# A change to a kernel

A Trainium2 kernel in raw Bass. Each change is traced through the code before it is run; then its result is given, and at the end why.

## The inputs

From the reference program:

~~~python
D_MODEL = 1024
BATCH = 1
SEQ = 512
DEPTH = 2
GRID_W = 64
CTX_LEN = 256
N_MIXERS = 2
N_FNET_LAYERS = (DEPTH + 1) // 2
N_RWKV_LAYERS = DEPTH // 2
N_VRES_LAYERS = N_RWKV_LAYERS - 1
FNET_GROUPS = 4
FNET_GROUP_DIM = D_MODEL // FNET_GROUPS
HEAD_SIZE = 64
N_HEADS = D_MODEL // HEAD_SIZE
D_DECAY_LORA = 64
D_AAA_LORA = 64
D_MV_LORA = 32
D_GATE_LORA = 128
N_DIRS = 2
N_EXPERTS = 16
D_EXPERT = 1024
CAPACITY_FACTOR = 2
NORM_EPS = 1e-6
LNX_EPS = 64e-5
HEAD_DIM = 64
N_GROUP_HEADS = 4
GROUP_WIDTH = N_GROUP_HEADS * HEAD_DIM
MIX_WIDTH = 4 * GROUP_WIDTH
MLA_Q_RANK = 256
MLA_KV_RANK = 128
MLA_NOPE = 64
MLA_ROPE = 32
MLA_V = 64
SWA_KV_HEADS = 2
SWA_WINDOW = 128
IDX_HEADS = 8
IDX_DIM = 32
DSA_TOPK = 256
FOX_HEADS = 4
D_FF = 4 * D_MODEL
ROPE_THETA = 10000.0
Q_BLOCK = 128
EPS = 1e-6
IN_WIDTH = sum(IN_SPLITS)
_drawn_inputs = setup_inputs
def setup_inputs(seed=0):
    out = dict(first_inputs(seed))
    for name, value in second_inputs(seed + 1).items():
        if name != "x":
            out[name + "_2"] = value
    return out
def setup_inputs(seed=0):
    import zlib
    import numpy as np
    out = dict(_drawn_inputs(seed))
    spreads = {}
    factors = {'ada_b': 3.033,
     'fnet_bo': 7.535,
     'rw_w1': 3.38,
     'rw_w2': 3.361,
     'rw_lnx_b': 8.0,
     'mla_q_norm_2': 8.0,
     'mla_kv_norm_2': 5.794,
     'swa_sinks_2': 8.0,
     'fox_b_f_2': 3.88}
    for name, (base, spread) in spreads.items():
        noise = np.random.default_rng([zlib.crc32(name.encode()), seed]).standard_normal(out[name].shape)
        drawn = base * np.exp(spread * noise) if base else spread * noise
        out[name] = __import__('jax').numpy.asarray(drawn.astype(out[name].dtype))
    for name, factor in factors.items():
        out[name] = (out[name] * factor).astype(out[name].dtype)
    return out
~~~

## The kernel

This version passes the check below. Parts that the changes do not touch are left out, as marked.

~~~python
import concourse.bass as bass
from concourse import mybir
from contextlib import ExitStack, contextmanager
import math
import numpy as np
D = 1024
KT = D // 128
NX, NC = 512, 256
NE = 16
CAPX, CAPC = 2 * NX // NE, 2 * NC // NE
FILL = CAPX + CAPC
HALF = 512
RING = 3
ADA_SLABS, FNET_SLABS, EXPERT_SLABS, RWKV_SLABS, LAYER_SLABS = 24, 4, 6, 10, 24
SLABS = ADA_SLABS + FNET_SLABS + 2 * NE * EXPERT_SLABS + RWKV_SLABS + 2 * LAYER_SLABS
WORK = 24 * 1024 + 256
LORA_SLAB = ADA_SLABS + FNET_SLABS + NE * EXPERT_SLABS + 7
CH, GC = 64, 4
NCH, NCX = (NX + NC) // CH, NX // CH
HEADS = 4
TOPK = 128
NEG = -1e30
F_TILES = 18
TM_W = 652
VEC = {}
# ... lines 26 to 30 left out
NVEC = _n
# ... lines 32 to 46 left out
PER = {
# ... lines 48 to 54 left out
    def __init__(self):
        self.n = 0
        self.loops = []
    def at(self, more=0):
        v = self.n + more
        for i, per in self.loops:
            v = i * per + v
        return v
def place_in(order, name):
    return order.index(name) + 1
class Side:
    def __init__(self, eng, K):
        self.eng, self.K = eng, K
        self.t = {k: Tally() for k in ("slab", "filled", "fed", "asked", "answered", "afilled", "masked", "weighted", "normalised")}
        self.bank, self.abank, self.width = 0, 0, 8
    def add(self, name):
        self.t[name].n += 1
        return 1
    def next(self, name):
        self.t[name].n += 1
        return self.t[name].at()
    def first_bank(self):
        self.bank = 0
        return self.t["filled"].at()
    def reuses(self):
        return self.bank >= self.width
    def reused(self):
        return self.t["filled"].at(1 - self.width)
    def next_bank(self):
        self.bank += 1
        return self.K.banks[(self.bank - 1) % self.width]
    def split_banks(self):
        self.bank, self.abank, self.width = 0, 0, 4
    def next_act_bank(self):
        self.abank += 1
        return self.K.banks[4 + (self.abank - 1) % 4]
    def act_reuses(self):
        return self.abank >= 4
    def act_reused(self):
        return self.t["afilled"].at(-3)
    def mask_value(self, i, no):
        return i * PER["pair"]["masked"] + no
    def group(self, order, name):
        i, per = self.pair
        return i * per[order] + (self.K.first[order] + place_in(self.K.orders[order], name))
    def slot(self):
        return self.t["slab"].n % RING
    def landed(self):
        turn = self.t["slab"]
        v = 16 * (turn.n // RING + 1)
        for i, per in turn.loops:
            v = i * (16 * per // RING) + v
        return v
    def next_slab(self):
        self.t["slab"].n += 1
        return self.K.ring[(self.t["slab"].n - 1) % RING]
    @contextmanager
    def loop(self, name, turns):
        first = {k: t.n for k, t in self.t.items()}
        with self.eng.Fori(0, turns) as i:
            for k, t in self.t.items():
                t.loops.append((i, PER[name].get(k, 0)))
            yield i
            for k, t in self.t.items():
                t.loops.pop()
                got = t.n - first[k]
                if got and got != PER[name].get(k, 0):
                    self.K.wrong.add((name, k, got))
                if got:
                    t.n = first[k] + PER[name].get(k, 0) * turns
def build(nc, slabs_d, vecs_d, tabs1_d, tabs2_d, aux_d, x_d, ctx_d, out_d, spill_d):
    f32 = mybir.dt.float32
    ALU = mybir.AluOpType
    ACT = mybir.ActivationFunctionType
    AX = mybir.AxisListType.X
    stack = ExitStack()
    with stack:
        def sb(name, shape):
            return stack.enter_context(nc.sbuf_tensor(name, shape, f32))
        def sem(name):
            return stack.enter_context(nc.semaphore(name))
# ... lines 136 to 142 left out
        work = sb("work", [128, WORK])
        ksum_t = sb("ksum_t", [128, NX])
        P = [stack.enter_context(nc.psum_tensor(f"bank{i}", [128, 512], f32)) for i in range(8)]
        slab_loaded = [sem(f"slab_loaded{s}") for s in range(RING)]
        filled_act, drained_act, masked, spilled, pe_steps, weighted, normalised = (sem(n) for n in ("filled_act", "drained_act", "masked", "spilled", "pe_steps", "weighted", "normalised"))
        slab_used, filled, drained, fed, mix_used = (sem(n) for n in ("slab_used", "filled", "drained", "fed", "mix_used"))
        asked, answered, tables_loaded, aux_loaded, stored = (sem(n) for n in ("asked", "answered", "tables_loaded", "aux_loaded", "stored"))
# ... lines 150 to 153 left out
        def vec(name):
            return vecs[:, VEC[name][0]:VEC[name][1]]
        def tab(name):
            return tabs1[:, TAB1[name][0]:TAB1[name][1]]
        def cut(whole, at, *shape):
            n = math.prod(shape)
            v = whole[:, at:at + n]
            if len(shape) == 2:
                v = v.rearrange("p (a b) -> p a b", a=shape[0])
            if len(shape) == 3:
                v = v.rearrange("p (a b c) -> p a b c", a=shape[0], b=shape[1])
            return v
        def flat(t):
            return t[:, :, :].rearrange("p a b -> p (a b)")
        ident, ones, headones = tab("ident"), tab("ones"), tab("headones")
        levels = tab("level").rearrange("p (d l c) -> p d l c", d=2, l=6)
        strict = tab("strict").rearrange("p (d c) -> p d c", d=2)
        incl = tab("incl").rearrange("p (d c) -> p d c", d=2)
        norm_g = vec("norm_g").rearrange("p (l j k) -> p l j k", l=2, j=2)
        mixes = vec("mix").rearrange("p (j k) -> p j k", j=6)
# ... lines 174 to 181 left out
        AB = cut(work, 0, 6, 4 * 512)
        htok = cut(work, 0, 6, D)
        o = 6 * D
        aff_wide, o = cut(work, o, 6, NE + 2), o + 6 * (NE + 2)
        stok, o = cut(work, o, 6, NE + 2), o + 6 * (NE + 2)
        aff = aff_wide[:, :, 0:NE]
        amax, o = cut(work, o, 6), o + 6
        affe, o = cut(work, o, 2, 6), o + 12
        affT, o = cut(work, o, 768), o + 768
        left, o = cut(work, o, 768), o + 768
        slot, o = cut(work, o, 768), o + 768
        top8, o = cut(work, o, 8), o + 8
        pickx, o = [cut(work, o + j * 4 * CAPX, 4, CAPX) for j in range(2)], o + 8 * CAPX
        pickc, o = [cut(work, o + j * 2 * CAPC, 2, CAPC) for j in range(2)], o + 4 * CAPC
        eselx, o = cut(work, o, 2 * CAPX), o + 2 * CAPX
        eselc, o = cut(work, o, 2 * CAPC), o + 2 * CAPC
        xsT, o = [cut(work, o + j * KT * 96, KT, 96) for j in range(2)], o + 2 * KT * 96
        hid, o = [cut(work, o + j * KT * 96, KT, 96) for j in range(2)], o + 2 * KT * 96
        gact, o = cut(work, o, 4, 96), o + 4 * 96
        putx, o = cut(work, o, NX), o + NX
        putc, o = cut(work, o, NC), o + NC
        gate, o = cut(work, o, 2), o + 2
        ysx, o = cut(work, o, D), o + D
        ysc, o = cut(work, o, D), o + D
        ones768, o = cut(work, o, 768), o + 768
        Rx, o = cut(work, 0, KT, NX), KT * NX
# ... lines 208 to 217 left out
        NT, MT, QB, QK, BK, AM = ([] for _ in range(6))
# ... lines 219 to 239 left out
        XX = [z.rearrange("p (x c n) -> p x c n", x=2, c=NCH) for z in (rxf[:, 0:1536], scaled[0])]
        X, XT = ([z[:, j, :, :] for z in XX] for j in range(2))
        T = MT
        NL = [rxf[:, 1536 + j * 768:1536 + (j + 1) * 768].rearrange("p (c n) -> p c n", c=NCH) for j in range(2)]
        WU = [z.rearrange("p (c n) -> p c n", c=NCH) for z in (rxf[:, 1536:3072], scaled[1])]
# ... lines 245 to 248 left out
        Z = [Zs[:, d * CH:(d + 1) * CH] for d in range(2)]
# ... lines 250 to 259 left out
        def tab2(name):
            return tabs2[:, TAB2[name][0]:TAB2[name][1]]
# ... lines 262 to 272 left out
        ring_in = flat(ring[(SLABS - 2 * LAYER_SLABS + 5) % RING])
        SS, PTs = ([z, cut(ring_in, j * HEADS * NX, HEADS, NX)] for j, z in enumerate((S, PT)))
        score, rest, keep = Fm[:, 0, :], Fm[:, 1, :], Fm[:, 2, :]
        cumk = rcf.rearrange("p (h n) -> p h n", h=HEADS)
# ... lines 277 to 280 left out
        mx, mxn, sums, esink = ([hcf[:, at + 4 * j:at + 4 * j + 4] for at in (1344, 1920)] for j in range(4))
# ... lines 282 to 284 left out
        OT = hx
        def heads(v):
            out = []
            for h in range(HEADS):
                r, r32 = 64 * (h % 2), 32 * h
                rows, rows32 = slice(r, r + 64), slice(r32, r32 + 32)
                if v == "mla":
                    out.append(([(QN, h // 2, KN, h // 2, rows), (QR, None, Fm, 16, rows32)],
                                (VA, 128 * (h // 2)), h // 2, rows))
                elif v == "swa":
                    out.append(([(Fm, 3 + h // 2, Fm, 5, rows)], (VT, 0), 2 + h // 2, rows))
                elif v == "dsa":
                    out.append(([(Fm, 6 + h // 2, Fm, 8 + h // 2, rows)], (VT, 128 + 128 * (h // 2)), 4 + h // 2, rows))
                else:
                    out.append(([(Fm, 12 + h // 2, Fm, 14 + h // 2, rows)], (VT, 384 + 128 * (h // 2)), 6 + h // 2, rows))
            return out
        SCALE = {"mla": 96 ** -0.5, "swa": 64 ** -0.5, "dsa": 64 ** -0.5, "fox": 64 ** -0.5}
        VARIANTS = ("mla", "swa", "dsa", "fox")
        ROPED = [(Fm, 3, 64), (Fm, 4, 64), (Fm, 5, 64), (Fm, 6, 64), (Fm, 7, 64), (Fm, 8, 64), (Fm, 9, 64),
                 (QR, None, 32), (Fm, 10, 32), (Fm, 11, 32), (Fm, 16, 32), (Fm, 17, 32)]
        def tile(t, j):
            return t if j is None else t[:, j, :]
        def span(v, i):
            return (128 * max(0, i - 1) if v == "swa" else 0), 128 * (i + 1)
        ATTENTION = [(v, i) for v in VARIANTS for i in range(4)]
        CHAIN = [tuple(range(NCH)), (3, 2, 1, 0) + tuple(range(NCH - 1, 3, -1))]
        BATCHES = [slice(GC * b, GC * b + GC) for b in range(3)]
        def gathers(ctx):
            return (range(0, 4), range(4, KT)) if ctx else (range(0, KT),)
        UNITS = [(d_, bi_, b_) for d_ in range(2) for bi_, b_ in enumerate(BATCHES)]
        PAIR_DVE = [("sum", 0), ("sum", 1)] + [("vt", b_) for b_ in range(3)]
        PAIR_DVE += [(n_, d_, b_) for d_, b_, _ in UNITS for n_ in ("NT", "MT")]
        PAIR_DVE += [("X0", d_, b_) for d_, b_, _ in UNITS]
        PAIR_DVE += [("XX", d_, l_, b_) for l_ in range(1, 6) for d_, b_, _ in UNITS]
        PAIR_DVE += [(n_, d_, b_) for d_, b_, _ in UNITS for n_ in ("AR", "Bc", "Y0") if b_ or n_ != "Y0"]
        PAIR_ACT = [("pre", d_, j_) for d_ in range(2) for j_ in range(4)]
        PAIR_ACT += [(n_, d_, b_) for d_, b_, _ in UNITS for n_ in ("BK", "At")]
        PAIR_ACT += [("MV", d_, b_) for d_, b_, _ in UNITS]
        PAIR_ACT += [("T", d_, l_, b_) for l_ in range(1, 6) for d_, b_, _ in UNITS]
        PAIR_ACT += [("WU", d_, b_) for d_, b_, _ in UNITS]
        def mask_no(d, l, b):
            return 6 * l + 3 * d + b + 1
        W_MIX = [(1, "w", 1, 1), (4, "a", 1, 1), (5, "g", 1, 1), (0, "r", 4, 2), (2, "k", 4, 2), (3, "v", 4, 2)]
# ... lines 328 to 345 left out
        def _(pe):
            me = Side(pe, K)
            t = me.t
            def mm(out, lhsT, rhs, k, n):
                return pe.matmul(out, lhsT, rhs, start=(k == 0), stop=(k == n - 1))
            def square_sums(parts):
                pe.wait_ge(fed, me.next("fed"))
                pe.wait_ge(drained, me.first_bank())
                for sq, n, w in parts:
                    if me.reuses():
                        pe.wait_ge(drained, me.reused())
                    b = me.next_bank()
                    for k in range(n):
                        m = mm(b[:, 0:w], ones, sq[:, k, 0:w], k, n)
                    m.then_inc(filled, me.add("filled"))
            def transposed(parts):
                if me.reuses():
                    pe.wait_ge(drained, me.reused())
                b = me.next_bank()
                for in_, rows, at in parts:
                    m = pe.transpose(b[0:in_.shape[1], at:at + rows], in_, ident[0:rows, 0:rows])
                m.then_inc(filled, me.add("filled"))
            def dense(src, segs, then=None):
                pe.wait_ge(slab_loaded[me.slot()], me.landed())
                w = me.next_slab()
                for j in range(4):
                    for h, n in segs:
                        if me.reuses():
                            pe.wait_ge(drained, me.reused())
                        b = me.next_bank()
                        for k in range(KT):
                            m = mm(b[:, 0:n], w[:, k, j * 128:(j + 1) * 128], h[:, k, :], k, KT)
                        m.then_inc(filled, me.add("filled"))
                pe.drain().then_inc(slab_used, 1)
            pe.wait_ge(tables_loaded, 64)
            pe.wait_ge(answered, 1)
            def ada_slab(n):
                pe.wait_ge(slab_loaded[me.slot()], me.landed())
                w = me.next_slab()
                for k in range(KT):
                    m = mm(P[n][0:2, :], cs[:, k, :], w[:, k, :], k, KT)
                m.then_inc(filled, me.add("filled"))
                pe.drain().then_inc(slab_used, 1)
# ... lines 389 to 402 left out
            pe.wait_ge(drained, me.first_bank())
            pe.wait_ge(slab_loaded[me.slot()], me.landed())
            w = me.next_slab()
            wf = w[:, :, :].rearrange("p a b -> p (a b)")
# ... lines 407 to 416 left out
            pe.wait_ge(drained, me.first_bank())
            pe.wait_ge(slab_loaded[me.slot()], me.landed())
            wx = me.next_slab()
            for f in range(KT):
                g, half = f // 2, f % 2
                for seg, tiles in ((0, range(0, 4)), (1, range(4, 6))):
# ... lines 423 to 426 left out
                    for part in range(2):
                        for j, tt in enumerate(tiles):
                            at = g * 512 + part * 256 + half * 128
                            if seg == 0:
                                rhs, wdt = wx[:, part * 4 + j, :], NX
                            else:
                                rhs, wdt = wf[:, 1024 + (part * 2 + j) * 256:1024 + (part * 2 + j + 1) * 256], NC
                            m = mm(b[:, 0:wdt], AB[:, tt, at:at + 128], rhs, n, 2 * len(tiles))
                            n += 1
                    m.then_inc(filled, me.add("filled"))
# ... lines 437 to 441 left out
            def moe(l, ctx):
                tiles = 6 if ctx else 4
                S_ = CAPX + CAPC if ctx else CAPX
                W = NX + NC * ctx
# ... lines 446 to 448 left out
                def htile(k, tt):
                    return hx[:, k, tt * 128:(tt + 1) * 128] if tt < 4 else hc[:, k, (tt - 4) * 128:(tt - 3) * 128]
# ... lines 451 to 457 left out
                for tt in range(tiles):
                    for half in range(2):
                        transposed([(htile(4 * half + j, tt), 128, 128 * j) for j in range(4)])
                pe.wait_ge(fed, me.next("fed"))
                transposed([(aff[:, tt, :], 128, 128 * tt) for tt in range(4)])
# ... lines 463 to 468 left out
                for tt in range(tiles):
                    m = pe.transpose(b[:, tt * NE:(tt + 1) * NE], slot[0:NE, tt * 128:(tt + 1) * 128], ident[0:NE, 0:NE])
                m.then_inc(filled, me.add("filled"))
                pe.wait_ge(fed, me.next("fed"))
                pe.wait_ge(drained, me.first_bank())
                def bank():
                    pe.wait_ge(drained, me.reused())
                    return me.next_bank()
                def slab():
                    pe.wait_ge(slab_loaded[me.slot()], me.landed())
                    return me.next_slab()
                with me.loop("expert_ctx" if ctx else "expert", NE // 2):
                    for j in range(2):
                        for fs in gathers(ctx):
                            b = bank()
                            for q, f in enumerate(fs):
                                cols = slice(f * 128, (f + 1) * 128)
                                for tt in range(4):
                                    m = mm(b[:, q * S_:q * S_ + CAPX], htok[:, tt, cols], pickx[j][:, tt, :], tt, 4)
                                if ctx:
                                    for tt in range(2):
                                        m = mm(b[:, q * S_ + CAPX:(q + 1) * S_], htok[:, 4 + tt, cols], pickc[j][:, tt, :], tt, 2)
                            m.then_inc(filled, me.add("filled"))
                    b = bank()
                    for j in range(2):
                        for tt in range(4):
                            m = mm(b[0:CAPX, j:j + 1], pickx[j][:, tt, :], affe[:, j, tt:tt + 1], tt, 4)
                    m.then_inc(filled, me.add("filled"))
                    if ctx:
                        b = bank()
                        for j in range(2):
                            for tt in range(2):
                                m = mm(b[CAPX:S_, j:j + 1], pickc[j][:, tt, :], affe[:, j, 4 + tt:5 + tt], tt, 2)
                        m.then_inc(filled, me.add("filled"))
                    mm(bank()[:, 0:NX], eselx[0:NE, :], slot[0:NE, 0:NX], 0, 1).then_inc(filled, me.add("filled"))
                    if ctx:
                        mm(bank()[0:2 * CAPC, 0:NC], eselc[0:NE, :], slot[0:NE, NX:W], 0, 1).then_inc(filled, me.add("filled"))
                    for j in range(2):
                        pe.wait_ge(fed, me.next("fed"))
                        for _ in range(4):
                            w = slab()
                            b = bank()
                            for m4 in range(4):
                                for k in range(KT):
                                    m = mm(b[:, m4 * FILL:(m4 + 1) * FILL], w[:, k, m4 * 128:(m4 + 1) * 128], xsT[j][:, k, :], k, KT)
                            m.then_inc(filled, me.add("filled"))
                            pe.drain().then_inc(slab_used, 1)
                    me.add("fed")
                    for half in range(2):
                        for j in range(2):
                            if half == 0:
                                pe.wait_ge(fed, me.next("fed"))
                            w = slab()
                            b = bank()
                            for k in range(KT):
                                m = mm(b[0:S_, :], hid[j][:, k, 0:S_], w[:, k, :], k, KT)
                            m.then_inc(filled, me.add("filled"))
                            pe.drain().then_inc(slab_used, 1)
                    for half in range(2):
                        pe.wait_ge(fed, me.next("fed"))
                        for f in range(4 * half, 4 * half + 4):
                            mm(bank()[:, :], ysx[:, f * 128:(f + 1) * 128], putx, 0, 1).then_inc(filled, me.add("filled"))
                            if ctx and f % 2:
                                b = bank()
                                for q in range(2):
                                    m = mm(b[:, q * NC:(q + 1) * NC], ysc[0:2 * CAPC, (f - 1 + q) * 128:(f + q) * 128], putc[0:2 * CAPC, :], 0, 1)
                                m.then_inc(filled, me.add("filled"))
                pe.wait_ge(drained, me.first_bank())
            moe(0, True)
            square_sums([(sqx, KT, NX), (sqc, KT, NC)])
            pe.wait_ge(slab_loaded[me.slot()], me.landed())
            lora = me.next_slab()
            for j, what, mt, ns in W_MIX:
                segs = [(256, NX)] if what in "rg" else [(256, NX), (0, NC)]
                for half in range(ns):
                    if what in "wag":
                        w, first = lora, 128 * "wag".index(what)
                    else:
                        pe.wait_ge(slab_loaded[me.slot()], me.landed())
                        w, first = me.next_slab(), 0
                    pe.wait_ge(drained, me.first_bank())
                    banks = {(m4, at): me.next_bank() for m4 in range(mt) for at, _ in segs}
                    for k in range(KT):
# ... lines 552 to 558 left out
                        if k < KT - 1:
                            m.then_inc(mix_used, 1)
                    if what not in "wav":
                        pe.drain().then_inc(slab_used, 1)
            pe.wait_ge(slab_loaded[me.slot()], me.landed())
            me.next_slab()
            K.first = {"dve": t["filled"].n, "act": t["afilled"].n}
            K.orders = {"dve": PAIR_DVE, "act": PAIR_ACT}
            two = (slice(0, 64), slice(64, 128))
            def heads2(out, lhsT, rhs, k=0, n=1):
                for r in two:
                    m = pe.matmul(out[r], lhsT[r], rhs[r], start=(k == 0), stop=(k == n - 1))
                return m
            def turn2(out, in_):
                lower, upper = two
                pe.transpose(out[lower], in_[lower], eye2[lower])
                return pe.matmul(out[upper], in_[upper], eye2[upper], start=True, stop=True)
            with me.loop("pair", KT) as i:
# ... lines 577 to 591 left out
                for d in range(2):
                    rows = two[d]
                    for lhsT, rhs in ((w2p, HW), (a2p, HA)):
                        for a, n in ((0, NC), (NC, NX)):
                            if me.act_reuses():
                                pe.wait_ge(drained_act, me.act_reused())
                            mm(me.next_act_bank()[:, 0:n], lhsT[rows, :], rhs[rows, a:a + n], 0, 1).then_inc(filled_act, me.add("afilled"))
                for d in range(2):
                    pe.wait_ge(fed, me.next("fed"))
# ... lines 601 to 728 left out
            with me.loop("layer", 2):
# ... lines 730 to 732 left out
                for sl in range(5):
                    pe.wait_ge(slab_loaded[me.slot()], me.landed())
                    w = me.next_slab()
                    for j in range(4 if sl < 4 else 2):
# ... lines 737 to 742 left out
                    if sl < 4:
                        pe.drain().then_inc(slab_used, 1)
                pe.wait_ge(slab_loaded[me.slot()], me.landed())
                w5 = me.next_slab()
                for ww, c0, n in ((w, 256, 256), (w5, 0, TM_W - 256)):
# ... lines 748 to 790 left out
                    mm(b[:, :], tab2(f"rot{d}"), tile(tl, j), 0, 1).then_inc(filled, me.add("filled"))
# ... lines 792 to 803 left out
                def scores(v, i):
                    k0, k1 = span(v, i)
                    q = slice(128 * i, 128 * i + 128)
                    if v == "dsa" and i > 0:
                        for h in range(8):
                            rows = slice(32 * (h % 4), 32 * (h % 4) + 32)
                            pe.wait_ge(drained, me.reused())
                            mm(me.next_bank()[:, 0:k1], Fm[rows, 10 + h // 4, q], Fm[rows, 17, 0:k1], 0, 1).then_inc(filled, me.add("filled"))
                    for parts, _, _, _ in heads(v):
                        for qt, qj, kt_, kj, rows in parts:
                            if me.reuses():
                                pe.wait_ge(drained, me.reused())
                            b = me.next_bank()
                            mm(b[:, 0:k1 - k0], tile(qt, qj)[rows, q], tile(kt_, kj)[rows, k0:k1], 0, 1).then_inc(filled, me.add("filled"))
                scores(*ATTENTION[0])
                scores(*ATTENTION[1])
# ... lines 820 to 850 left out
                pe.wait_ge(drained, me.first_bank())
                for half in range(2):
                    banks = [me.next_bank() for _ in range(4)]
                    for kg in range(4):
                        pe.wait_ge(slab_loaded[me.slot()], me.landed())
                        w = me.next_slab()
                        for j in range(4):
# ... lines 858 to 864 left out
        def _(act):
            me = Side(act, K)
            t = me.t
            def root(x):
                act.wait_ge(asked, me.next("asked"))
                act.activation(x, x, ACT.Sqrt)
                act.drain().then_inc(answered, me.add("answered"))
# ... lines 872 to 875 left out
            def moe(l, ctx):
                tiles = 6 if ctx else 4
                S_ = CAPX + CAPC if ctx else CAPX
                root(rstd[:, 0:NX + NC * ctx])
                act.wait_ge(asked, me.next("asked"))
                act.activation(aff[:, 0:tiles, :], aff[:, 0:tiles, :], ACT.Exp)
                act.drain().then_inc(answered, me.add("answered"))
                me.first_bank()
                with me.loop("expert_ctx" if ctx else "expert", NE // 2):
                    me.bank += 2 * len(gathers(ctx)) + (4 if ctx else 2)
                    for _ in range(4):
                        b, _ = me.next_bank(), me.next_bank()
                        act.wait_ge(asked, me.next("asked"))
                        act.activation(gact[:, :, 0:S_], b[:, 0:4 * FILL].rearrange("p (a b) -> p a b", a=4)[:, :, 0:S_], ACT.Silu)
                        act.drain().then_inc(answered, me.add("answered"))
            moe(0, True)
            root(rstd)
            act.wait_ge(asked, me.next("asked"))
            act.dma_start(spill_d, rxf).then_inc(spilled, 16)
# ... lines 895 to 959 left out
                def exponentials(u):
                    v, i = ATTENTION[u]
                    n = span(v, i)[1] - span(v, i)[0]
                    act.wait_ge(asked, me.next("asked"))
                    for h in range(HEADS):
                        act.activation(SS[u % 2][:, h, 0:n], SS[u % 2][:, h, 0:n], ACT.Exp, bias=mxn[u % 2][:, h:h + 1], accum_out=sums[u % 2][:, h:h + 1])
                    if v == "swa":
                        act.activation(esink[u % 2], esink[u % 2], ACT.Exp)
                    act.drain().then_inc(answered, me.add("answered"))
# ... lines 969 to 985 left out
        def _(v):
            me = Side(v, K)
            t = me.t
            def pass_on():
                v.memset(cell, 0.0)
            def tt(out, a, b, op):
                v.tensor_tensor(out, a, b, op)
            def ts(out, a, s1, op0, s2=None, op1=None):
                if op1 is None:
                    v.tensor_scalar(out, a, s1, None, op0)
                else:
                    v.tensor_scalar(out, a, s1, s2, op0, op1)
            def stt(out, a, s, b, op0, op1):
                v.scalar_tensor_tensor(out, a, s, b, op0, op1)
            def bc(x, *shape):
                return x.to_broadcast(list(shape))
            def inverse_roots(parts, root, eps):
                at = 0
                for w, n in parts:
                    v.wait_ge(filled, me.next("filled"))
                    b = me.next_bank()
                    ts(root[:, at:at + w], b[:, 0:w], 1.0 / n, ALU.mult, eps, ALU.add)
                    v.drain().then_inc(drained, 1)
                    at += w
                v.drain().then_inc(asked, me.add("asked"))
                v.wait_ge(answered, me.next("answered"))
                v.reciprocal(root[:, 0:at], root[:, 0:at])
                v.drain()
# ... lines 1014 to 1031 left out
            def modulated(l, which):
                return lambda k, j: (mod[:, l, 3 * which + 1, k, j:j + 1], mod[:, l, 3 * which, k, j:j + 1])
# ... lines 1034 to 1085 left out
            def moe(l, ctx):
                tiles = 6 if ctx else 4
                S_ = CAPX + CAPC if ctx else CAPX
                W = NX + NC * ctx
# ... lines 1090 to 1106 left out
                v.drain()
                tt(af, af, bc(am.unsqueeze(2), 128, tiles, NE), ALU.mult)
                v.drain().then_inc(fed, me.add("fed"))
                for tile_ in range(tiles):
                    for half in range(2):
                        v.wait_ge(filled, me.next("filled"))
                        b = me.next_bank()
                        v.tensor_copy(htok[:, tile_, half * 512:(half + 1) * 512], b[:, :])
                        v.drain().then_inc(drained, 1)
                v.wait_ge(filled, me.next("filled"))
# ... lines 1117 to 1125 left out
                v.tensor_copy(left[0:NE, 0:W], affT[0:NE, 0:W])
                for a, n, cap, first in ((0, NX, CAPX, 0.0), (NX, NC, CAPC, float(CAPX)))[:1 + ctx]:
                    part = left[0:NE, a:a + n]
                    for _ in range(cap // 8):
# ... lines 1130 to 1133 left out
                v.drain()
                ts(left[0:NE, 0:W], left[0:NE, 0:W], -1.0, ALU.is_equal)
                v.drain()
                for a, n, first in ((0, NX, 0.0), (NX, NC, float(CAPX)))[:1 + ctx]:
                    v.tensor_tensor_scan(slot[0:NE, a:a + n], ones768[0:NE, a:a + n], left[0:NE, a:a + n], first, ALU.mult, ALU.add)
                v.drain()
                tt(slot[0:NE, 0:W], slot[0:NE, 0:W], left[0:NE, 0:W], ALU.mult)
                v.drain()
                ts(slot[0:NE, 0:W], slot[0:NE, 0:W], -1.0, ALU.add)
                v.drain().then_inc(fed, me.add("fed"))
                v.wait_ge(filled, me.next("filled"))
                b = me.next_bank()
                v.tensor_copy(stok[:, 0:tiles, 0:NE], b[:, 0:tiles * NE].rearrange("p (t e) -> p t e", e=NE))
                v.drain().then_inc(drained, 1)
                v.memset(aff_wide[:, :, NE:NE + 2], 0.0)
                v.memset(stok[:, :, NE:NE + 2], -1.0)
                v.drain()
                def picks(first):
                    for j in range(2):
                        tt(pickx[j][:, :, :], bc(tab("iota_row")[:, 0:CAPX].unsqueeze(1), 128, 4, CAPX),
                           bc(stok[:, 0:4, bass.ds(first + j, 1)], 128, 4, CAPX), ALU.is_equal)
                        if ctx:
                            tt(pickc[j][:, :, :], bc(tab("iota_row")[:, CAPX:CAPX + CAPC].unsqueeze(1), 128, 2, CAPC),
                               bc(stok[:, 4:6, bass.ds(first + j, 1)], 128, 2, CAPC), ALU.is_equal)
                            v.tensor_copy(eselc[0:NE, j * CAPC:(j + 1) * CAPC], bc(ident[0:NE, bass.ds(first + j, 1)], NE, CAPC))
                        v.tensor_copy(eselx[0:NE, j * CAPX:(j + 1) * CAPX], bc(ident[0:NE, bass.ds(first + j, 1)], NE, CAPX))
                        v.tensor_copy(affe[:, j, 0:tiles].unsqueeze(2), aff_wide[:, 0:tiles, bass.ds(first + j, 1)])
                    v.drain().then_inc(fed, me.add("fed"))
                if not ctx:
                    for j in range(2):
                        v.memset(xsT[j][:, :, CAPX:FILL], 0.0)
                picks(0)
                me.first_bank()
                with me.loop("expert_ctx" if ctx else "expert", NE // 2) as e:
                    for j in range(2):
                        for fs in gathers(ctx):
                            v.wait_ge(filled, me.next("filled"))
                            b = me.next_bank()
                            v.tensor_copy(xsT[j][:, fs[0]:fs[-1] + 1, 0:S_], b[:, 0:len(fs) * S_].rearrange("p (a b) -> p a b", a=len(fs)))
                            v.drain().then_inc(drained, 1)
                        v.drain().then_inc(fed, me.add("fed"))
                    v.wait_ge(filled, me.next("filled"))
                    v.tensor_copy(gate[0:CAPX, :], me.next_bank()[0:CAPX, 0:2])
                    v.drain().then_inc(drained, 1)
                    if ctx:
                        v.wait_ge(filled, me.next("filled"))
                        v.tensor_copy(gate[CAPX:S_, :], me.next_bank()[CAPX:S_, 0:2])
                        v.drain().then_inc(drained, 1)
                    v.wait_ge(filled, me.next("filled"))
                    ts(putx, me.next_bank()[:, 0:NX], tab("iota_col")[:, 0:1], ALU.is_equal)
                    v.drain().then_inc(drained, 1)
                    if ctx:
                        v.wait_ge(filled, me.next("filled"))
                        ts(putc[0:2 * CAPC, :], me.next_bank()[0:2 * CAPC, 0:NC], tab("iota_col")[0:2 * CAPC, 1:2], ALU.is_equal)
                        v.drain().then_inc(drained, 1)
                    picks(e * 2 + 2)
                    for j in range(2):
                        for half in range(2):
                            v.wait_ge(filled, me.next("filled"))
                            me.next_bank()
                            v.wait_ge(filled, me.next("filled"))
                            bu = me.next_bank()
                            pass_on()
                            v.drain().then_inc(asked, me.add("asked"))
                            v.wait_ge(answered, me.next("answered"))
                            tt(hid[j][:, 4 * half:4 * half + 4, 0:S_], gact[:, :, 0:S_], bu[:, 0:4 * FILL].rearrange("p (a b) -> p a b", a=4)[:, :, 0:S_], ALU.mult)
                            v.drain().then_inc(drained, 2)
                        v.drain().then_inc(fed, me.add("fed"))
                    for half in range(2):
                        cols = slice(half * 512, (half + 1) * 512)
                        for j in range(2):
                            v.wait_ge(filled, me.next("filled"))
                            b = me.next_bank()
                            ts(ysx[j * CAPX:(j + 1) * CAPX, cols], b[0:CAPX, :], gate[0:CAPX, j:j + 1], ALU.mult)
                            if ctx:
                                ts(ysc[j * CAPC:(j + 1) * CAPC, cols], b[CAPX:S_, :], gate[CAPX:S_, j:j + 1], ALU.mult)
                            v.drain().then_inc(drained, 1)
                        v.drain().then_inc(fed, me.add("fed"))
                    for f in range(KT):
                        v.wait_ge(filled, me.next("filled"))
                        b = me.next_bank()
                        stt(resx[:, f, :], b[:, :], mod[:, l, 5, f, 0:1], resx[:, f, :], ALU.mult, ALU.add)
                        v.drain().then_inc(drained, 1)
                        if ctx and f % 2:
                            v.wait_ge(filled, me.next("filled"))
# ... lines 1219 to 1228 left out
            def shifted(k):
                g = hxg[:, k, :, :]
                src, dst, edge = [
                    ((slice(None), slice(0, 63)), (slice(None), slice(1, 64)), (slice(None), slice(0, 1))),
                    ((slice(None), slice(1, 64)), (slice(None), slice(0, 63)), (slice(None), slice(63, 64))),
                    ((slice(0, 7), slice(None)), (slice(1, 8), slice(None)), (slice(0, 1), slice(None))),
                    ((slice(1, 8), slice(None)), (slice(0, 7), slice(None)), (slice(7, 8), slice(None)))][k // 2]
                tt(dxg[:, dst[0], dst[1]], g[:, src[0], src[1]], g[:, dst[0], dst[1]], ALU.subtract)
                ts(dxg[:, edge[0], edge[1]], g[:, edge[0], edge[1]], -1.0, ALU.mult)
                c = hc[:, k, :]
                s, d, e = ((slice(0, NC - 1), slice(1, NC), slice(0, 1)) if k < KT // 2 else
                           (slice(1, NC), slice(0, NC - 1), slice(NC - 1, NC)))
                tt(dc[:, d], c[:, s], c[:, d], ALU.subtract)
                ts(dc[:, e], c[:, e], -1.0, ALU.mult)
            stream = 0
            v.drain().then_inc(asked, me.add("asked"))
            for j, what, mt, ns in W_MIX:
                for half in range(ns):
                    me.first_bank()
                    for k in range(KT):
# ... lines 1249 to 1476 left out
            with me.loop("layer", 2) as l:
# ... lines 1478 to 1544 left out
                def weights(u):
                    v.wait_ge(answered, me.next("answered"))
                    if ATTENTION[u][0] == "swa":
                        tt(sums[u % 2], sums[u % 2], esink[u % 2], ALU.add)
                        v.drain()
                    v.reciprocal(sums[u % 2], sums[u % 2])
                    v.drain().then_inc(weighted, 1)
                def logits(u):
                    va, i = ATTENTION[u]
                    S = SS[u % 2]
# ... lines 1555 to 1699 left out
        half = d // 2
# ... lines 1701 to 1720 left out
    def seq(T):
        m = np.arange(T)
        a = 2 * np.pi * (np.outer(m, m) % T) / T
        r = 1.0 / math.sqrt(T * 256)
        both = np.stack([np.cos(a) * r, -np.sin(a) * r])
        return both.reshape(2, T // 128, 128, T).transpose(2, 0, 1, 3).reshape(128, -1)
# ... lines 1727 to 1730 left out
def lay_out(i):
# ... lines 1732 to 1736 left out
    def add(w):
        nonlocal n
        k, cols = w.shape
        for c in range(0, cols, 512):
            part = w[:, c:c + 512]
            slabs[n].reshape(128, 8, 512)[:, 0:k // 128, 0:part.shape[1]] = part.reshape(k // 128, 128, -1).transpose(1, 0, 2)
            n += 1
    def moe(l):
        for e in range(0, NE, 2):
            for j in range(2):
                for h in range(2):
                    add(g["moe_wg"][l, e + j][:, 512 * h:512 * h + 512])
                    add(g["moe_wu"][l, e + j][:, 512 * h:512 * h + 512])
            for h in range(2):
                for j in range(2):
                    add(g["moe_wd"][l, e + j][:, 512 * h:512 * h + 512])
# ... lines 1753 to 1769 left out
    cols = [np.arange(e - s, e) for s, e in zip(sizes, ends)]
    (acq, ackv, akr, bq, bk, bv, cq, ck, cv, cqi, cki, cw, dq, dk, dv, df) = cols
    swap = np.concatenate([np.arange(64 * h, 64 * h + 64) for h in (0, 2, 1, 3)])
    order = np.concatenate([acq, ackv, bq[swap], bk, cq, ck, cqi, dq, dk, np.tile(akr, 4), np.tile(cki, 4), bv, cv, dv, cw, df])
# ... lines 1774 to 1788 left out
    def tiles(v):
        return v.reshape(-1, 128).T
    def rows(v):
        return np.broadcast_to(v.reshape(1, -1), (128, v.size))
    parts = {
# ... lines 1794 to 1807 left out
def kernel(**inputs):
# ... lines 1809 to 1814 left out
    args = [nc.dram_tensor(name, a.shape, _mybir.dt.from_np(a.dtype), kind="ExternalInput").ap() for name, a in arrays.items()]
    out = nc.dram_tensor("outT", (D, NX), _mybir.dt.float32, kind="ExternalOutput").ap()
    spill = nc.dram_tensor("spill", (128, KT * NX), _mybir.dt.float32, kind="Internal").ap()
# ... lines 1818 to 1821 left out
~~~

## The check

Each version is built for the chip and then run in the instruction-level simulator with its race detector on. The run must end, and the outputs must be finite and agree with the reference within bounds. A version can fail by a data race, a semaphore race, a deadlock, NaN or inf, wrong values, a read of memory that it has not written, or a refusal by the build. The simulator fills memory that was never written with NaN and refuses most reads of bytes that still belong to an earlier tile.

## Change 1, to the kernel above

~~~diff
--- before.py
+++ after.py
@@ -191,8 +191,10 @@
         left, o = cut(work, o, 768), o + 768
         slot, o = cut(work, o, 768), o + 768
         top8, o = cut(work, o, 8), o + 8
-        pickx, o = [cut(work, o + j * 4 * CAPX, 4, CAPX) for j in range(2)], o + 8 * CAPX
-        pickc, o = [cut(work, o + j * 2 * CAPC, 2, CAPC) for j in range(2)], o + 4 * CAPC
+        pickx, o = cut(work, o, 4, 2 * CAPX), o + 8 * CAPX
+        pickc, o = cut(work, o, 2, 2 * CAPC), o + 4 * CAPC
+        xtok, o = cut(work, o, D), o + D
+        ctok, o = cut(work, o, D // 2), o + D // 2
         eselx, o = cut(work, o, 2 * CAPX), o + 2 * CAPX
         eselc, o = cut(work, o, 2 * CAPC), o + 2 * CAPC
         xsT, o = [cut(work, o + j * KT * 96, KT, 96) for j in range(2)], o + 2 * KT * 96
@@ -309,8 +311,6 @@
         ATTENTION = [(v, i) for v in VARIANTS for i in range(4)]
         CHAIN = [tuple(range(NCH)), (3, 2, 1, 0) + tuple(range(NCH - 1, 3, -1))]
         BATCHES = [slice(GC * b, GC * b + GC) for b in range(3)]
-        def gathers(ctx):
-            return (range(0, 4), range(4, KT)) if ctx else (range(0, KT),)
         UNITS = [(d_, bi_, b_) for d_ in range(2) for bi_, b_ in enumerate(BATCHES)]
         PAIR_DVE = [("sum", 0), ("sum", 1)] + [("vt", b_) for b_ in range(3)]
         PAIR_DVE += [(n_, d_, b_) for d_, b_, _ in UNITS for n_ in ("NT", "MT")]
@@ -478,33 +478,44 @@
                     pe.wait_ge(slab_loaded[me.slot()], me.landed())
                     return me.next_slab()
                 with me.loop("expert_ctx" if ctx else "expert", NE // 2):
-                    for j in range(2):
-                        for fs in gathers(ctx):
-                            b = bank()
-                            for q, f in enumerate(fs):
-                                cols = slice(f * 128, (f + 1) * 128)
-                                for tt in range(4):
-                                    m = mm(b[:, q * S_:q * S_ + CAPX], htok[:, tt, cols], pickx[j][:, tt, :], tt, 4)
-                                if ctx:
-                                    for tt in range(2):
-                                        m = mm(b[:, q * S_ + CAPX:(q + 1) * S_], htok[:, 4 + tt, cols], pickc[j][:, tt, :], tt, 2)
-                            m.then_inc(filled, me.add("filled"))
+                    for half in range(2):
+                        b = bank()
+                        for tt in range(4):
+                            m = mm(b[:, :], pickx[:, tt, :], htok[:, tt, half * 512:(half + 1) * 512], tt, 4)
+                        m.then_inc(filled, me.add("filled"))
+                    if ctx:
+                        b = bank()
+                        for half in range(2):
+                            for tt in range(2):
+                                m = mm(b[half * 64:half * 64 + 64, :], pickc[:, tt, :], htok[:, 4 + tt, half * 512:(half + 1) * 512], tt, 2)
+                        m.then_inc(filled, me.add("filled"))
                     b = bank()
                     for j in range(2):
                         for tt in range(4):
-                            m = mm(b[0:CAPX, j:j + 1], pickx[j][:, tt, :], affe[:, j, tt:tt + 1], tt, 4)
+                            out = b[0:CAPX, j:j + 1] if ctx else b[j * CAPX:(j + 1) * CAPX, 0:1]
+                            m = mm(out, pickx[:, tt, j * CAPX:(j + 1) * CAPX], affe[:, j, tt:tt + 1], tt, 4)
+                        if ctx:
+                            for tt in range(2):
+                                m = mm(b[CAPX:S_, j:j + 1], pickc[:, tt, j * CAPC:(j + 1) * CAPC], affe[:, j, 4 + tt:5 + tt], tt, 2)
+                    if ctx:
+                        m = mm(b[0:2 * CAPC, NC:2 * NC], eselc[0:NE, :], slot[0:NE, NX:W], 0, 1)
                     m.then_inc(filled, me.add("filled"))
+                    mm(bank()[:, 0:NX], eselx[0:NE, :], slot[0:NE, 0:NX], 0, 1).then_inc(filled, me.add("filled"))
+                    pe.wait_ge(fed, me.next("fed"))
+                    for half in range(2):
+                        b = bank()
+                        for q in range(4):
+                            m = pe.transpose(b[:, q * 128:(q + 1) * 128], xtok[:, half * 512 + q * 128:half * 512 + (q + 1) * 128], ident)
+                        m.then_inc(filled, me.add("filled"))
                     if ctx:
                         b = bank()
-                        for j in range(2):
-                            for tt in range(2):
-                                m = mm(b[CAPX:S_, j:j + 1], pickc[j][:, tt, :], affe[:, j, 4 + tt:5 + tt], tt, 2)
+                        pe.sem_inc(pe_steps)
+                        for f in range(KT):
+                            rows = slice(f // 4 * 64, f // 4 * 64 + 64)
+                            m = pe.transpose(b[:, f * 64:(f + 1) * 64], ctok[rows, f % 4 * 128:(f % 4 + 1) * 128], ident[rows, rows])
                         m.then_inc(filled, me.add("filled"))
-                    mm(bank()[:, 0:NX], eselx[0:NE, :], slot[0:NE, 0:NX], 0, 1).then_inc(filled, me.add("filled"))
-                    if ctx:
-                        mm(bank()[0:2 * CAPC, 0:NC], eselc[0:NE, :], slot[0:NE, NX:W], 0, 1).then_inc(filled, me.add("filled"))
+                    pe.wait_ge(fed, me.next("fed"))
                     for j in range(2):
-                        pe.wait_ge(fed, me.next("fed"))
                         for _ in range(4):
                             w = slab()
                             b = bank()
@@ -519,10 +530,13 @@
                             if half == 0:
                                 pe.wait_ge(fed, me.next("fed"))
                             w = slab()
-                            b = bank()
+                            if ctx or j == 0:
+                                b = bank()
+                            rows = slice(0, S_) if ctx else slice(j * CAPX, (j + 1) * CAPX)
                             for k in range(KT):
-                                m = mm(b[0:S_, :], hid[j][:, k, 0:S_], w[:, k, :], k, KT)
-                            m.then_inc(filled, me.add("filled"))
+                                m = mm(b[rows, :], hid[j][:, k, 0:S_], w[:, k, :], k, KT)
+                            if ctx or j:
+                                m.then_inc(filled, me.add("filled"))
                             pe.drain().then_inc(slab_used, 1)
                     for half in range(2):
                         pe.wait_ge(fed, me.next("fed"))
@@ -882,7 +896,7 @@
                 act.drain().then_inc(answered, me.add("answered"))
                 me.first_bank()
                 with me.loop("expert_ctx" if ctx else "expert", NE // 2):
-                    me.bank += 2 * len(gathers(ctx)) + (4 if ctx else 2)
+                    me.bank += 8 if ctx else 6
                     for _ in range(4):
                         b, _ = me.next_bank(), me.next_bank()
                         act.wait_ge(asked, me.next("asked"))
@@ -1150,10 +1164,10 @@
                 v.drain()
                 def picks(first):
                     for j in range(2):
-                        tt(pickx[j][:, :, :], bc(tab("iota_row")[:, 0:CAPX].unsqueeze(1), 128, 4, CAPX),
+                        tt(pickx[:, :, j * CAPX:(j + 1) * CAPX], bc(tab("iota_row")[:, 0:CAPX].unsqueeze(1), 128, 4, CAPX),
                            bc(stok[:, 0:4, bass.ds(first + j, 1)], 128, 4, CAPX), ALU.is_equal)
                         if ctx:
-                            tt(pickc[j][:, :, :], bc(tab("iota_row")[:, CAPX:CAPX + CAPC].unsqueeze(1), 128, 2, CAPC),
+                            tt(pickc[:, :, j * CAPC:(j + 1) * CAPC], bc(tab("iota_row")[:, CAPX:CAPX + CAPC].unsqueeze(1), 128, 2, CAPC),
                                bc(stok[:, 4:6, bass.ds(first + j, 1)], 128, 2, CAPC), ALU.is_equal)
                             v.tensor_copy(eselc[0:NE, j * CAPC:(j + 1) * CAPC], bc(ident[0:NE, bass.ds(first + j, 1)], NE, CAPC))
                         v.tensor_copy(eselx[0:NE, j * CAPX:(j + 1) * CAPX], bc(ident[0:NE, bass.ds(first + j, 1)], NE, CAPX))
@@ -1165,27 +1179,39 @@
                 picks(0)
                 me.first_bank()
                 with me.loop("expert_ctx" if ctx else "expert", NE // 2) as e:
-                    for j in range(2):
-                        for fs in gathers(ctx):
-                            v.wait_ge(filled, me.next("filled"))
-                            b = me.next_bank()
-                            v.tensor_copy(xsT[j][:, fs[0]:fs[-1] + 1, 0:S_], b[:, 0:len(fs) * S_].rearrange("p (a b) -> p a b", a=len(fs)))
-                            v.drain().then_inc(drained, 1)
-                        v.drain().then_inc(fed, me.add("fed"))
-                    v.wait_ge(filled, me.next("filled"))
-                    v.tensor_copy(gate[0:CAPX, :], me.next_bank()[0:CAPX, 0:2])
-                    v.drain().then_inc(drained, 1)
+                    for half in range(2):
+                        v.wait_ge(filled, me.next("filled"))
+                        v.tensor_copy(xtok[:, half * 512:(half + 1) * 512], me.next_bank()[:, :])
+                        v.drain().then_inc(drained, 1)
                     if ctx:
                         v.wait_ge(filled, me.next("filled"))
-                        v.tensor_copy(gate[CAPX:S_, :], me.next_bank()[CAPX:S_, 0:2])
+                        v.tensor_copy(ctok, me.next_bank()[:, :])
                         v.drain().then_inc(drained, 1)
+                    v.drain().then_inc(fed, me.add("fed"))
+                    v.wait_ge(filled, me.next("filled"))
+                    b = me.next_bank()
+                    if ctx:
+                        v.tensor_copy(gate[0:S_, :], b[0:S_, 0:2])
+                        ts(putc[0:2 * CAPC, :], b[0:2 * CAPC, NC:2 * NC], tab("iota_col")[0:2 * CAPC, 1:2], ALU.is_equal)
+                    else:
+                        v.tensor_copy(gate[:, 0:1], b[:, 0:1])
+                    v.drain().then_inc(drained, 1)
                     v.wait_ge(filled, me.next("filled"))
                     ts(putx, me.next_bank()[:, 0:NX], tab("iota_col")[:, 0:1], ALU.is_equal)
                     v.drain().then_inc(drained, 1)
+                    for half in range(2):
+                        v.wait_ge(filled, me.next("filled"))
+                        b = me.next_bank()[:, :].rearrange("p (f s) -> p f s", f=4)
+                        for j in range(2):
+                            v.tensor_copy(xsT[j][:, 4 * half:4 * half + 4, 0:CAPX], b[:, :, j * CAPX:(j + 1) * CAPX])
+                        v.drain().then_inc(drained, 1)
                     if ctx:
                         v.wait_ge(filled, me.next("filled"))
-                        ts(putc[0:2 * CAPC, :], me.next_bank()[0:2 * CAPC, 0:NC], tab("iota_col")[0:2 * CAPC, 1:2], ALU.is_equal)
+                        b = me.next_bank()[:, :].rearrange("p (f s) -> p f s", f=KT)
+                        for j in range(2):
+                            v.tensor_copy(xsT[j][:, :, CAPX:S_], b[:, :, j * CAPC:(j + 1) * CAPC])
                         v.drain().then_inc(drained, 1)
+                    v.drain().then_inc(fed, me.add("fed"))
                     picks(e * 2 + 2)
                     for j in range(2):
                         for half in range(2):
@@ -1201,12 +1227,15 @@
                         v.drain().then_inc(fed, me.add("fed"))
                     for half in range(2):
                         cols = slice(half * 512, (half + 1) * 512)
-                        for j in range(2):
+                        if not ctx:
+                            v.wait_ge(filled, me.next("filled"))
+                            ts(ysx[:, cols], me.next_bank()[:, :], gate[:, 0:1], ALU.mult)
+                            v.drain().then_inc(drained, 1)
+                        for j in range(2 * ctx):
                             v.wait_ge(filled, me.next("filled"))
                             b = me.next_bank()
                             ts(ysx[j * CAPX:(j + 1) * CAPX, cols], b[0:CAPX, :], gate[0:CAPX, j:j + 1], ALU.mult)
-                            if ctx:
-                                ts(ysc[j * CAPC:(j + 1) * CAPC, cols], b[CAPX:S_, :], gate[CAPX:S_, j:j + 1], ALU.mult)
+                            ts(ysc[j * CAPC:(j + 1) * CAPC, cols], b[CAPX:S_, :], gate[CAPX:S_, j:j + 1], ALU.mult)
                             v.drain().then_inc(drained, 1)
                         v.drain().then_inc(fed, me.add("fed"))
                     for f in range(KT):
~~~

### Trace

1. The diff, hunk by hunk.
   - Layout: `pickx` and `pickc` become one tensor each of the same total size. `xtok` (1024 columns) and `ctok` (512) are added, and later offsets move by 1536.
   - `gathers` is removed.
   - PE loop head: gathers are now token-major. The gate, context gate and `eselc` products share a bank when `ctx`. Transposes of `xtok` and `ctok` follow, with `pe.sem_inc(pe_steps)` and two `fed` waits.
   - PE down projection: without `ctx`, both experts share a bank.
   - ACT: `me.bank += 8 if ctx else 6`.
   - DVE: `picks` slices, the new drains of the loop head, and the `ysx` scaling.

2. Space. With CAPX = 64 and CAPC = 32, the columns run: `htok` 6144; up to `top8` 8690; picks 9330; `xtok` and `ctok` 10866; `eselx`, `eselc` 11058; `xsT` 12594; `hid` 14130; `gact` 14514; `putx`, `putc` 15282; `gate` 15284; `ysx`, `ysc` 17332; `ones768` 18100. `WORK` is 24832, so the chain fits. Whether a left-out cut of `work` holds live data between 16564 and 18100 is not printed.

3. Do the counts still fit the unchanged `PER`, whose lines are left out?
   - `filled`, `ctx`, before: 4 gathers + 2 gates + `putx` + `putc` = 8, then 8 + 4 + 12 = 32. After: 2 + 1 + gate 1 + `putx` 1 + transposes 2 + 1 = 8, then 8 + 4 + 12 = 32.
   - `filled`, no `ctx`, before: 2 + 1 + 1 = 4, then 8 + 4 + 8 = 24. After: 2 + 1 + 1 + 2 = 6, then 8 + 2 + 8 = 24.
   - `fed`, before: 2 + picks 1 + 2 + 2 = 7. After: 1 + 1 + 1 + 2 + 2 = 7.
   
   Both bank totals are multiples of 8, so the static bank choice repeats each trip. `drained` rises by the same 32 or 24, with the gate-up pairs giving 2 each.

4. Do the engines name the same banks? With `ctx`, PE and DVE use banks 0 to 7 for the head and ACT starts at 8, which is bank 0. Without `ctx` the head uses 0 to 5 and ACT starts at 6, then 8, 10 and 12. PE's first gate-up fill is bank 6 there. These agree.

5. Can the two new `fed` waits deadlock? PE fills `xtok` twice, `ctok`, the gate and `putx`, then waits for fed 1. DVE signals fed 1 after the `ctok` copy and needs only earlier fills. PE then makes the transposes and waits for fed 2, which DVE gives after the `xsT` copies. DVE reaches them through the gate and `putx`, already filled. Fed 3 is `picks`, matched by `me.add("fed")`; 4 and 5 are `hid`, 6 and 7 `ysx`. On trip 2 the next gather reads `pickx` after PE waited for fed 7, so fed 3 is covered. The last trip behaves alike; `picks(16)` uses the two padded columns.

6. Are buffers rewritten too early? `picks(e * 2 + 2)` comes after DVE has waited for the transposes, and PE completes in program order, so all reads of picks, `affe`, `eselx` and `eselc` have ended. `xtok` and `ctok` are rewritten on the next trip after later fills were seen. `xsT` is rewritten after the gate-up fills, and `putx` after the last scatter fill. Drains separate the DVE's own writes and reads of `gate`.

7. Are new reads fully written? `pickx[:, tt, :]` has 128 columns, so `xtok` is written over 128 rows and 1024 columns. `pickc` writes 64 rows in each half, so `ctok` is full. `gate[0:S_, :]` reads rows 0 to 63 and 64 to 95, columns 0 and 1, all written for both `j`. Without `ctx`, `b[:, 0:1]` has both halves. `xsT` columns 64 to 95 without `ctx` still come from the retained memset.

8. Are the indices right? `xtok` transpose `q` of `half` gives feature tile `4 * half + q` with slots `j * 64` onward; the copy slices exactly that. `ctok` row block `f // 4` and column block `f % 4` give tile `f` at `f * 64`; the copy takes `j * CAPC`. Without `ctx`, `b[64:128, :]` holds expert 1, matching `gate[64:128, 0:1]` and `ysx` rows.

9. Does any `start` destroy another open group? The Trainium skill, in its PSUM page, says that `first_mm` clears bits, not data, over a bank and the quadrants written. In the gate bank each group ends before the next starts. The halves of `ctok`, and the down projections sharing a bank, lie in quadrants 0–1 and 2–3. Finished data survive.

10. Are operands legal? Partition starts are 0 or 64, each output is at most one bank, and each DVE operation reads one PSUM tensor. The transposes use `ident[rows, rows]`, starting at the same partition as `ctok[rows, ...]`.

11. Do the `ctok` transposes collide in their bank? Trips f = 0 to 3 take rows 0 to 63; f = 4 to 7 take rows 64 to 127. All write all 128 partitions of one bank, at disjoint columns. The skill's PSUM page says that different row tiles may not write one bank at the same time and that software must keep them apart. Between f = 3 and f = 4 no line waits; `pe.sem_inc(pe_steps)` stands before f = 0 only. On the chip this is a real hazard. The TensorE page also says matmuls start and complete in order, which orders the values but does not forbid overlap. Other row-split writes printed, such as those in `scores` and `heads2`, use separate banks or separate partitions, or wait on `drained` or `drained_act` before a bank is reused. This suspicion stays open: whether the simulator reports two same-engine writes to disjoint addresses as a conflict is not shown.

12. Does the extra increment upset a wait? `pe_steps` gains 1 per `ctx` trip, 8 in all. No printed line waits on it, and it has no tally in `Side`. Its other uses are left out.

13. Weighing. Counts, banks, waits, indices, written extents and space all close. The main open place is step 11, possible rather than certain in the simulator, with step 12 and the left-out cuts of `work` in step 2 unseen. The riskiest new access is the f = 4 transpose into the bank that f = 3 writes. In-order completion, the disjoint columns and `filled` on f = 7 close its data order, but not the bank rule. The forecast is a narrow pass, with a PSUM bank conflict as the likeliest failure.

Verdict before the run: it passes the check (chance of passing: 59 in 100).

### Result

The version failed with a data race.

~~~text
PsumBankConflict: PSUM bank conflict (core 0): PE WRITE(bank7) and the earlier PE WRITE(bank7) both use PSUM bank 7, partitions 0-31, and nothing orders them: the earlier instruction is PE instruction #738 and engine PE is only synchronized with PE instructions through #712. PSUM collision: two Tensor Engine matmuls from different row tiles (stationary operands at SBUF partitions 0 and 64, tiling mode 64x128) write the same PSUM bank quadrant (partitions 0-127 and 0-127) without ordering. The PE array runs different row tiles of one tiling mode concurrently; on trn2 this is NRT error 1004 (PSUM_COLLISION) at 4 or more fp32 columns per matmul and silently wrong sums at 1-2 columns.
Prior Instruction I-831 :  PE Matmult out=[dt.float32@bank7_set+192:[[512, 128], [1, 64]]] in=[dt.float32@tabs1_sb_set:[[2338, 64], [1, 64]], dt.float32@work_set+10738:[[24832, 64], [1, 128]]] start_tensor_calc=True stop_tensor_calc=True is_transpose=True tile_size=(64, 128) tile_position=(0, 0) 
Current Instruction I-832 :  PE Matmult out=[dt.float32@bank7_set+256:[[512, 128], [1, 64]]] in=[dt.float32@tabs1_sb_set+149696:[[2338, 64], [1, 64]], dt.float32@work_set+1599602:[[24832, 64], [1, 128]]] start_tensor_calc=True stop_tensor_calc=True is_transpose=True tile_size=(64, 128) tile_position=(64, 0) 
~~~

## Trying a fix

Step 11 found this fault: I-831 is transpose f = 3 at column 192 of bank7, from partition 0; I-832 is f = 4 at column 256, from partition 64. Four 128-row transposes leave only one row tile; the stray `pe_steps` increment of step 12 goes too.

~~~diff
--- before.py
+++ after.py
@@ -510,8 +510,6 @@
                     if ctx:
                         b = bank()
-                        pe.sem_inc(pe_steps)
-                        for f in range(KT):
-                            rows = slice(f // 4 * 64, f // 4 * 64 + 64)
-                            m = pe.transpose(b[:, f * 64:(f + 1) * 64], ctok[rows, f % 4 * 128:(f % 4 + 1) * 128], ident[rows, rows])
+                        for q in range(4):
+                            m = pe.transpose(b[:, q * 128:(q + 1) * 128], ctok[:, q * 128:(q + 1) * 128], ident)
                         m.then_inc(filled, me.add("filled"))
                     pe.wait_ge(fed, me.next("fed"))
@@ -1208,7 +1206,9 @@
                     if ctx:
                         v.wait_ge(filled, me.next("filled"))
-                        b = me.next_bank()[:, :].rearrange("p (f s) -> p f s", f=KT)
-                        for j in range(2):
-                            v.tensor_copy(xsT[j][:, :, CAPX:S_], b[:, :, j * CAPC:(j + 1) * CAPC])
+                        b = me.next_bank()[:, :].rearrange("p (f s) -> p f s", f=4)
+                        for half in range(2):
+                            for j in range(2):
+                                at = half * 64 + j * CAPC
+                                v.tensor_copy(xsT[j][:, 4 * half:4 * half + 4, CAPX:S_], b[:, :, at:at + CAPC])
                         v.drain().then_inc(drained, 1)
                     v.drain().then_inc(fed, me.add("fed"))
~~~

Block `q` holds tile `q` in columns 0 to 63 and tile `4 + q` in 64 to 127, which the four copies sort. All 128 rows of `ctok` are written, and `filled`, `drained`, `fed` and bank counts stay. Dropping the increment restores the old `pe_steps` count. The new risk is a slip in the column order; a fault that the conflict hid, such as live data under the longer layout of `work`, weighs more. Chance of passing: 82 in 100.

The patched version passed the check.

The run confirms that the check passes with one row tile in that bank; the patched version was not run on a chip. The patch cures the fault and adds no wait: each 128-row transpose moves tiles `q` and `4 + q` together, and the copies sort them. It gives up the split into eight 64-row transposes and uses four DVE copies in place of two. Dropping `pe.sem_inc(pe_steps)` was not tested alone, so the run does not show that the increment did harm.

## Why change 1 failed

The deciding rule is in the message and in the Trainium skill's PSUM page: different row tiles may not write one bank at the same time, and software must keep them apart. The conflict is per bank and quadrant, so disjoint columns do not help.

Before the change there were no `ctok` transposes: the context gathers multiplied `htok` by `pickc[j]` over all 128 rows, so no bank of theirs was written by two row tiles.

A chip would be harmed too: the page records error 1004 at 4 or more fp32 columns per matmul, and here each transpose wrote 64. This kernel on a chip: not run.

The trace in hindsight. Step 11 reached the exact pair and the rule, then left it open: "whether the simulator reports two same-engine writes to disjoint addresses as a conflict is not shown." The result shows that it does for this pair, whose row tiles differ. Step 13 then called the place "possible rather than certain" and forecast a pass, although no printed line orders f = 3 before f = 4.

Step 11 rightly said that in-order completion does not forbid overlap: the TensorE page says that matmuls of different row groups run concurrently while completing in order, so that order is no protection. Step 10's "Partition starts are 0 or 64" misses the re-indented `ysc[j * CAPC:(j + 1) * CAPC, cols]`, which starts at partition 32 for j = 1; that line was there before the change and did no harm.

Step 5 says PE "fills `xtok` twice, `ctok`"; PE fills banks, and the DVE copies them. Its counts and those of step 3 recount correctly, and the patched version, which keeps them, passed. Step 12's question stays open, since the patched version drops the increment.

To carry over. When a change makes TensorE matmuls or transposes read operands from different start partitions with fewer than 128 rows, check whether two such row tiles of one tiling mode write one PSUM bank and quadrant with neither a drain nor a wait for the earlier one's completion between them; disjoint columns and in-order completion do not separate them.
